# A change to a kernel

A Trainium2 kernel in raw Bass. Each change is traced through the code before it is run; then its result is given, and at the end why.

## The inputs

From the reference program:

~~~python
D_MODEL = 2048
BATCH = 1
SEQ = 256
DEPTH = 1
MEM_LEN = 256
A_HEADS = 6
A_HEAD_DIM = 128
A_KV_RANK = 256
IDX_HEADS = 16
IDX_DIM = 64
TOPK_MAX = 256
Q_BLOCK = 128
B_HEADS = 12
B_KV_HEADS = 2
B_HEAD_DIM = 64
WINDOW = 128
BAND_BLOCK = 128
C_HEADS = 4
C_HEAD_DIM = 128
NUM_BUCKETS = 32
MAX_DISTANCE = 128
EPS = 1e-6
A_WIDTH = A_HEADS * A_HEAD_DIM
B_WIDTH = B_HEADS * B_HEAD_DIM
B_KV_WIDTH = B_KV_HEADS * B_HEAD_DIM
C_WIDTH = C_HEADS * C_HEAD_DIM
N_BRANCH = 3
IN_SIZES = (A_WIDTH, A_KV_RANK, IDX_HEADS * IDX_DIM, IDX_DIM, IDX_HEADS, A_WIDTH,
            B_WIDTH, B_KV_WIDTH, B_KV_WIDTH, B_WIDTH,
            C_WIDTH, C_WIDTH,
            N_BRANCH * D_MODEL)
IN_COLS = sum(IN_SIZES)
N_META = 16
POOL_WIDTH = D_MODEL // 2
POOL_WINDOWS = (2, 4, 8, 16)
N_POOL_GROUPS = len(POOL_WINDOWS)
POOL_GROUP_DIM = POOL_WIDTH // N_POOL_GROUPS
CONV_WIDTH = D_MODEL // 2
CONV_KERNEL = 31
D_FF = 4 * D_MODEL
IN_COLS_2 = POOL_WIDTH + 2 * CONV_WIDTH + 2 * D_MODEL
def setup_inputs(seed=0):
    out = dict(first_inputs(seed))
    for name, value in second_inputs(seed + 1).items():
        if name != "x":
            out[name + "_2"] = value
    return out
def setup_inputs(seed=0):
    import zlib
    import numpy as np
    out = dict(_drawn_inputs(seed))
    spreads = {}
    factors = {'norm_g': 2.907,
     'kv_norm_g': 8.0,
     'idx_k_ln_g': 4.277,
     'idx_k_ln_b': 7.786,
     'q_norm_a': 8.0,
     'k_norm_a': 8.0,
     'q_norm_b': 8.0,
     'k_norm_b': 8.0,
     'sinks_b': 200.0,
     'mem_norm_g': 8.0,
     'q_norm_c': 8.0,
     'k_norm_c': 8.0,
     'gate_bias': 8.0,
     'b_dw_2': 200.0,
     'conv_ln_b_2': 200.0,
     'meta_2': 6.211,
     'g_pre_mix_2': 8.0,
     'pool_scale_2': 8.0,
     'conv_ln_g_2': 64.0,
     'g_post_mix_2': 8.0,
     'g_pre_mlp_2': 8.0,
     'g_post_mlp_2': 8.0}
    for name, (base, spread) in spreads.items():
        noise = np.random.default_rng([zlib.crc32(name.encode()), seed]).standard_normal(out[name].shape)
        drawn = base * np.exp(spread * noise) if base else spread * noise
        out[name] = __import__('jax').numpy.asarray(drawn.astype(out[name].dtype))
    for name, factor in factors.items():
        out[name] = (out[name] * factor).astype(out[name].dtype)
    return out
~~~

## The kernel

This version passes the check below. Parts that the changes do not touch are left out, as marked.

~~~python
import math
from contextlib import ExitStack
import numpy as np
import concourse.bass as bass
from concourse import mybir
F32 = mybir.dt.float32
F32R = mybir.dt.float32r
ALU = mybir.AluOpType
ACT = mybir.ActivationFunctionType
AX = mybir.AxisListType.X
P = 128
D = 2048
KT = D // P
T = 256
META = 16
# ... lines 16 to 30 left out
ROW = 512
SLAB = 4
STAGES = 8
COPIES = 16
PAIRS = 4
# ... lines 36 to 63 left out
class Chain:
    def __init__(self, eng, sem):
        self.eng, self.sem, self.n, self.term = eng, sem, 0, 0
    def __call__(self, ins):
        ins.then_inc(self.sem, 1)
        self.n += 1
        self.eng.wait_ge(self.sem, self.n + self.term)
    def put(self, ins):
        ins.then_inc(self.sem, 1)
        self.n += 1
def repeat(eng, count, unroll, body, chain=None, links=0):
# ... lines 75 to 94 left out
    def __init__(self, steps, parts, unroll, by_tile=0, in_turns=0):
        self.steps, self.parts, self.unroll, self.by_tile = steps, parts, unroll, by_tile
# ... lines 97 to 100 left out
        self.S = len(self.pieces)
    def place(self, slab0, group0):
        self.slab0, self.group0 = slab0, group0
# ... lines 104 to 111 left out
def build(nc, A, out):
    ctx = ExitStack()
    with ctx:
        ctx.enter_context(nc.sbuf_tensor("arena", [P, 53200], F32))
        BASE = 16512
        def at(name, kb, shape, dt=F32):
            return nc.alloc_sbuf_tensor_at(name, shape, dt, offset=BASE + int(kb * KB))
        def sem(name):
            return ctx.enter_context(nc.semaphore(name))
# ... lines 121 to 123 left out
        stage_rows = at("stage_rows", 0, [P, STAGES, 2, ROW])
        high_rows = at("high_rows", 32, [P, PAIRS, 2, ROW], F32R)
        low_rows = at("low_rows", 48, [P, PAIRS, 2, ROW], F32R)
# ... lines 127 to 136 left out
        Z = 85
# ... lines 138 to 176 left out
        x_rows = at("x_rows", Z + 106, [P, 2, D])
        meta_in = at("meta_in", Z + 68, [META, D])
        meta_t = at("meta_t", Z + 76, [P, KT, META])
# ... lines 180 to 196 left out
        mix_gain = at("mix_gain", Z + 32, [P, D])
        gain_rows = at("gain_rows", Z + 40, [P, D])
# ... lines 199 to 204 left out
        aux = ctx.enter_context(nc.psum_tensor("aux", [P, 4, 512], F32))
# ... lines 206 to 212 left out
        sinks = small[:, 56:68]
# ... lines 214 to 223 left out
        landed = [sem(f"landed{s}") for s in range(STAGES)]
        issued, high_done, split_done, used, acc_free = sem("issued"), sem("high_done"), sem("split_done"), sem("used"), sem("acc_free")
        act_link, dve_link, pool_link = sem("act_link"), sem("dve_link"), sem("pool_link")
        S = {}
        def s(name):
            if name not in S:
                S[name] = sem(name)
            return S[name]
        starts = bucket_starts()
        A = {n: (v[0] if v.shape[0] == 1 else v) for n, v in A.items()}
# ... lines 234 to 303 left out
        jobs = {}
# ... lines 305 to 313 left out
        for w, b, slabs, before in (("w_up_a", 0, 3, 0), ("w_up_c", 2, 2, 3), ("w_up_b", 1, 3, 5)):
# ... lines 315 to 329 left out
        for q in range(4):
# ... lines 331 to 335 left out
            order.append((f"w_down{q}", Job(4, [Part(A["w_down_2"], 0, [2] * 8, None, ("f_ready", 8 * q), cols=ROW, stride=ROW, row0=q * KT, rows=f_pair)], 2, LAST if q == 3 else 0)))
        slab0 = group0 = 0
        for name, job in order:
            slab0, group0 = job.place(slab0, group0)
# ... lines 340 to 351 stand in the diff
            sp.dma_start((stage_rows if p.by_rows else stage)[:, slot, 0:kt, 0:p.cols], src.rearrange("(k p) n -> p k n", p=P)).then_inc(landed[slot], 16)
        def round_high(act, job, i, u, idx):
            n, n_static = job.slab(i, u, idx)
            p, _, k, kt, _ = job.pieces[idx]
            slot, pr = n_static % STAGES, n_static % PAIRS
            act.wait_ge(landed[slot], 16 * (n_static // STAGES + 1) + i * (16 * (job.unroll * job.S // STAGES)))
            if job is jobs["w_up_first"] and idx < 3:
                act.activation(first_high[:, idx], stage_rows[:, slot], ACT.Copy).then_inc(high_done, 1)
                return
# ... lines 361 to 366 stand in the diff
            slot, pr = n_static % STAGES, n_static % PAIRS
# ... lines 368 to 373 stand in the diff
                              high[:, pr, 0:kt, 0:p.cols].bitcast(F32), ALU.subtract).then_inc(split_done, 1)
        def stream(eng, split, name, body=None, chain=None, links=0, beside=None, lead=None, hold=0, at_once=False):
            job = jobs[name]
            tail = -(-PAIRS // job.S)
            def step(i, u, known):
                for idx, (_, part, _, _, last) in enumerate(job.pieces):
                    ahead = u * job.S + idx + PAIRS
                    at = (i * job.unroll + u) * job.S + idx if lead or hold else 0
# ... lines 382 to 385 left out
                    if hold and at >= job.steps * job.S - hold:
                        pass
                    elif known:
                        n = job.slab0 + i * job.unroll * job.S + ahead
                        if n < len(stream_of_slabs):
                            j2, s2, idx2 = stream_of_slabs[n]
                            split(eng, j2, s2 // j2.unroll, s2 % j2.unroll, idx2)
                    else:
                        split(eng, job, i, ahead // job.S, ahead % job.S)
                    if last and body and not at_once:
                        body(i, u, part)
                    if beside:
                        beside((i * job.unroll + u) * job.S + idx)
            count = job.steps - tail
            looped = 0 if beside or count // job.unroll < 2 else count // job.unroll * job.unroll
# ... lines 401 to 404 left out
        def by_tile(pe, job, i, u, between):
            pieces = list(enumerate(job.pieces))[-job.by_tile:]
            for t in range(2):
                for idx, (p, part, k0, kt, _) in pieces:
                    n, n_static = job.slab(i, u, idx)
                    pr = n_static % PAIRS
                    _, bank, _ = job.group(i, u, part)
                    if t == 0:
# ... lines 413 to 415 left out
                        pe.wait_ge(split_done, STAGES + n + 1)
# ... lines 417 to 430 left out
        def first_by_tile(pe, job, between):
            g, bank, _ = job.group(0, 0, 0)
            pe.wait_ge(acc_free, g + 1)
            for t in range(2):
                for idx in range(4):
                    n, n_static = job.slab(0, 0, idx)
                    p, _, k0, kt, _ = job.pieces[idx]
                    if t == 0:
                        pe.wait_ge(split_done, STAGES + n + 1)
# ... lines 440 to 443 left out
                    high_src, low_src = (first_high[:, idx], first_low[:, idx]) if idx < 3 else (high_rows[:, n_static % PAIRS], low_rows[:, n_static % PAIRS])
# ... lines 445 to 452 left out
        def multiply(pe, job, i, u, beside=None, between=None, first_slab=None):
            for idx, (p, part, k0, kt, last) in enumerate(job.pieces):
                if job.by_tile and i * job.unroll + u == job.steps - 1 and idx >= job.S - job.by_tile:
                    if idx == job.S - job.by_tile:
                        by_tile(pe, job, i, u, between)
                    continue
                if job is jobs["w_up_first"] and idx < 4:
                    if idx == 0:
                        first_by_tile(pe, job, between)
                    continue
# ... lines 463 to 466 left out
                pr = n_static % PAIRS
                by_k = first_slab if idx < 2 else None
                if p.ready and not by_k:
                    name, before = p.ready
# ... lines 471 to 476 stand in the diff
                    first, final = k0 + k == 0, last and k == kt - 1
                    high, low = (v[:, pr, k, 0:p.cols] for v in ((high_rows, low_rows) if p.by_rows else (w_high, w_low)))
# ... lines 479 to 484 left out
                for j in range(0 if p.rows else p.cols // P):
                    bk = acc[:, 2 * bank + j, :]
                    def tile(w, k):
                        return w[:, pr, k, j * P:(j + 1) * P]
                    if p.width:
# ... lines 490 to 496 left out
                        continue
# ... lines 498 to 505 left out
                if beside:
                    beside((i * job.unroll + u) * job.S + idx)
        def group_done(eng, job, i, u, part=0):
            g, bank, last = job.group(i, u, part)
            eng.wait_ge(used, PAIRS + last + 1)
# ... lines 511 to 513 left out
        def fold(dve, dst, banks):
            return dve.tensor_reduce(dst, banks.rearrange("p j (h t) -> p j t h", h=2), AX, ALU.add)
        block = ctx.enter_context(nc.Block())
        @block.sync
        def _(sp):
# ... lines 519 to 525 stand in the diff
                if name == "mem_kv":
                    xr = x_of_rows
                    for n in range(job.S):
                        if n == 0:
                            sp.dma_start(mem_t[:, 0, :], A["mem_t"][:, 0, :]).then_inc(s("mem_in0"), 16)
                        if n < 2:
                            for k in range(2):
                                if (n, k) == (0, 1):
                                    sp.dma_start(mem_t[:, 1, :], A["mem_t"][:, 1, :]).then_inc(s("mem_in5"), 16)
                                sp.dma_start(stage_rows[:, n, k, :], A["w_mem_kv"][k * P:(k + 1) * P, n * ROW:(n + 1) * ROW]).then_inc(s(f"first_in{n}") if k == 0 else landed[n], 16)
                            sp.sem_inc(issued, 1)
                        else:
                            load_slab(sp, job, 0, 0, n)
                        for c, lo, hi in MEM_AFTER.get(n, ()):
                            sp.dma_start(mem_t[:, lo:hi, :], A["mem_t"][:, lo:hi, :]).then_inc(s(f"mem_in{c}"), 16)
                        if n in X_AFTER:
                            for c in X_AFTER[n]:
                                cols = slice(c * 512, (c + 1) * 512)
                                sp.dma_start(x_in[:, :, cols], xr[:, cols].rearrange("(t p) d -> p t d", p=P)).then_inc(s("x_in"), 16)
                        if n == 9:
# ... lines 546 to 551 stand in the diff
                t, r = e // 4, e % 4
                sp.wait_ge(s("rows_ready"), e + 1)
                sp.dma_start(out[0, t * P:(t + 1) * P, r * ROW:(r + 1) * ROW], y_rows[:, t, r * ROW:(r + 1) * ROW]).then_inc(s("stored"), 16)
            sp.wait_ge(s("stored"), 16 * 8)
        @block.gpsimd
        def _(pool):
# ... lines 558 to 576 left out
            for r in range(P // COPIES):
                first = r * COPIES
                pool.wait_ge(used, PAIRS + jobs["early"].slab0 + READ_AT + 2 * r)
# ... lines 580 to 588 left out
            for h in range(A_HEADS):
# ... lines 590 to 592 left out
                pool.tensor_tensor(mk[:, 0:P], toep[:, h, P:T], work[:, 0:P], ALU.add).then_inc(s("masked"), 1)
                pool.tensor_tensor(mk[:, P:3 * P], toep[:, h, :], work[:, P:3 * P], ALU.add).then_inc(s("masked"), 1)
# ... lines 595 to 603 left out
            def load_bias(n):
# ... lines 605 to 610 left out
                pool.dma_start(bias_ring[:, n % 2, :], A["gate_bias"][cols].partition_broadcast(P)).then_inc(s(f"bias_in{n % 2}"), 16)
# ... lines 612 to 615 left out
            for n in range(6):
                load_bias(n)
            gated(3, late[:, L_CQ:L_CQ + 4, :], L_CGATE, 4)
# ... lines 619 to 627 stand in the diff
            for g in range(4):
                pool.wait_ge(s("glu_sig"), g + 1)
                v = glu[:, 2 * g:2 * g + 2, TAPS - 1 - META:]
                pool.tensor_tensor(v, v, gate[:, g % 2, :].rearrange("p (a t) -> p a t", a=2), ALU.mult).then_inc(s("glu_done"), 1)
            for q, g in enumerate(POOL_ORDER):
# ... lines 633 to 637 left out
                for r in range(g + 1):
                    dst = window[:, r % 2, :].rearrange("p (a t) -> p a t", a=2)
                    link(pool.tensor_tensor(dst[:, :, 2 * reach - 1:TM], src[:, :, 2 * reach - 1:TM], src[:, :, reach - 1:TM - reach], ALU.add))
                    src = dst
# ... lines 642 to 650 stand in the diff
                pool.wait_ge(s("row_squared"), e + 1)
                pool.tensor_tensor(v, v, gain_rows[:, r * ROW:(r + 1) * ROW], ALU.mult).then_inc(s("y_scaled"), 1)
        @block.scalar
        def _(act):
# ... lines 655 to 666 left out
            def high_unit(pair, gain, q, first):
                act.wait_ge(s("turned_pe"), q + 1)
                for a in range(2):
                    k = 2 * q + a
                    act.activation(pair[:, k, 0, :], aux[:, q % 4, a * T:(a + 1) * T], ACT.Copy, scale=column(gain, k)).then_inc(s("pair_high"), 1)
            def high_mem(k):
                act.activation(mem_pair[:, k, 0, :], mem_t[:, k, :], ACT.Copy, scale=column("mem_norm_g", k)).then_inc(s("pair_high"), 1)
# ... lines 674 to 687 left out
            for n in range(2):
                act.wait_ge(s(f"first_in{n}"), 16)
                act.activation(high_rows[:, n, 0, :], stage_rows[:, n, 0, :], ACT.Copy).then_inc(s("first_high"), 1)
# ... lines 691 to 694 left out
                act.activation(high_rows[:, n, 1, :], stage_rows[:, n, 1, :], ACT.Copy).then_inc(high_done, 1)
# ... lines 696 to 698 left out
            def mem_evacuate(step, dst):
                banks, group = group_done(act, jobs["mem_kv"], 0, 0, step)
                act.wait_ge(acc_free, 2 + group)
                for t in range(2):
                    act.activation(dst[:, t, :], banks[:, t, :], ACT.Copy).then_inc(s("mem_rows"), 1)
                act.wait_ge(s("mem_rows"), 2 * step + 2)
# ... lines 705 to 708 left out
            def beside_mem(n):
# ... lines 710 to 712 left out
                if n == 7:
                    act.wait_ge(s("input_squared"), 1)
# ... lines 715 to 721 stand in the diff
                    for q in (2 * (n - 11), 2 * (n - 11) + 1):
                        high_unit(hT, "norm_g", q, 8)
# ... lines 724 to 734 left out
            def square_steps(name, n):
                i = stages(SQUARE_AT[name], n, 0)
                if i is None:
# ... lines 738 to 771 left out
            def head_steps(name, n):
                unit = stages(TURN_AT[name], n, 0)
                if unit is not None:
# ... lines 775 to 784 left out
                    act.activation(dst, turned_banks[:, 0:w], ACT.Copy).then_inc(s("probs_copied"), len(unit))
                for h in stages(LOGITS_AT[name], n, 1) or ():
# ... lines 787 to 798 left out
                    if kind == "B":
                        for t in range(2):
                            act.activation(esink[:, b, t:t + 1], sinks[:, c:c + 1], ACT.Exp, bias=negmax[:, b, t:t + 1]).then_inc(s("sink_exps"), 1)
            def turned_keys(dst, bank, gain, turned, count, done):
                act.wait_ge(s(turned), count)
                act.activation(dst, aux[:, bank, :].rearrange("p (a t) -> p a t", a=2), ACT.Copy, scale=gain).then_inc(s(done), 1)
            def beside_early(n):
# ... lines 806 to 819 left out
                if n == 17:
                    for a in range(2):
                        act.activation(ckv_pair[:, a, 0, :], early[:, E_CKV + a, :], ACT.Copy, scale=column("kv_norm_g", a)).then_inc(s("ckv_high"), 1)
# ... lines 823 to 825 left out
            def kv_body(i, u, part):
# ... lines 827 to 832 left out
                for t in range(2):
                    act.activation(kv_rows[:, t, r * ROW:(r + 1) * ROW], banks[:, t, :], ACT.Copy, scale=rs_col("ckv", t)).then_inc(s("kv_rows"), 1)
                act.wait_ge(s("kv_rows"), 2 * r + 2)
                act.sem_inc(acc_free, 1)
            def bkv_body(i, u, part):
                banks, group = group_done(act, jobs["bkv"], 0, 0)
                act.wait_ge(acc_free, 2 + group)
                for t in range(2):
                    act.activation(bkv[:, t, :], banks[:, t, 0:2 * P], ACT.Copy).then_inc(s("bkv_rows"), 1)
# ... lines 842 to 848 left out
            def beside_late(name):
                def steps(n):
# ... lines 851 to 868 left out
                    if n == 55:
                        act.wait_ge(s("bk_turned"), 1)
                        act.activation(kT_b[:], aux[:, 1, 0:T], ACT.Copy, scale=k_gain[:, 2:3]).then_inc(s("kb_ready"), 1)
# ... lines 872 to 883 left out
            def silu(name, first, steps, gates, rounds, n):
                r = {0: 0, 1: 1, 4: 2}.get(n, rounds)
                if r < rounds:
                    if r == 0:
                        act.wait_ge(s("gate_used"), steps)
                    silu_step(first + r, gates, r)
            def gate_groups(name, n0, split_before, beside):
                def body(i, u, part):
                    if part == 1:
                        return
                    r = i * jobs[name].unroll + u
# ... lines 895 to 903 left out
            def high_turned(pair, q, bank, turned_sem, done):
                act.wait_ge(s(turned_sem), q + 1)
                act.activation(pair[:, 2 * q:2 * q + 2, 0, :], aux[:, bank, :].rearrange("p (a t) -> p a t", a=2), ACT.Copy).then_inc(s(done), 1)
            def high_scaled(pair, q, bank, first_col, gain, turned_sem, done):
                act.wait_ge(s(turned_sem), q + 1)
                for a in range(2):
                    k = 2 * q + a
                    act.activation(pair[:, k, 0, first_col:first_col + T], aux[:, bank, a * T:(a + 1) * T], ACT.Copy,
                                   scale=column(gain, k)).then_inc(s(done), 1)
            def merged_high(name, n):
                r = MERGED_AT[name].get(n)
                if r is not None:
                    for q in (2 * r, 2 * r + 1):
                        high_turned(merged_pair, q, q % 2, "merged_turned", "merged_high")
            def beside_up_b(n):
# ... lines 919 to 925 stand in the diff
                            act.wait_ge(s("meta_squared"), r)
                        act.activation(rstd[0:META, 0:ROW], meta_in[:, r * ROW:(r + 1) * ROW], ACT.Square,
# ... lines 928 to 934 left out
            def residual_squares(n):
                r = SQUARES_AT.get(n)
                if r is None:
# ... lines 938 to 945 left out
            def residual_high(name, n):
                r = RESIDUAL_AT[name].get(n)
                if r is not None:
# ... lines 949 to 966 left out
            def d_high(name, n):
# ... lines 968 to 972 left out
                act.activation(d_pair[:, 2 * g:2 * g + 2, 0, :], tmp[:, q % 2, 0:2 * T].rearrange("p (a t) -> p a t", a=2), ACT.Copy).then_inc(s("d_high"), 1)
            rounding("glu_in", glu_body, beside_values)
            rounding("pools", beside=lambda n: d_high("pools", n))
            def layer_norm_steps(n):
# ... lines 977 to 986 left out
                if q is not None:
                    act.wait_ge(s("conv_scaled"), q + 1)
                    for k in (2 * q, 2 * q + 1):
                        act.activation(square[:, q % 2, (k % 2) * T:(k % 2 + 1) * T], conv[:, k, :], ACT.Sigmoid,
                                       bias=column("conv_ln_b_2", k), scale=column("conv_ln_g_2", k)).then_inc(s("conv_sig"), 1)
                        act.wait_ge(s("conv_sig"), k + 1)
                        act.activation(conv[:, k, :], conv[:, k, :], ACT.Identity,
                                       bias=column("conv_ln_b_2", k), scale=column("conv_ln_g_2", k)).then_inc(s("conv_affine"), 1)
            def conv_high(q):
# ... lines 996 to 998 left out
                act.activation(conv_pair[:, 2 * q:2 * q + 2, 0, :], conv[:, 2 * q:2 * q + 2, :], ACT.Copy).then_inc(s("conv_high"), 1)
            def sigmoid_rows(dst, banks, done, count):
                for t in range(2):
                    act.activation(dst[t], banks[:, t, :], ACT.Sigmoid, scale=rs_1[:, t:t + 1]).then_inc(s(done), 1)
                act.wait_ge(s(done), count)
                act.sem_inc(acc_free, 1)
            def gate_b_body(i, u, part):
                r = 4 * i + u
                banks, group = group_done(act, jobs["conv_gates"], i, u, part)
                if part == 1:
                    for a in range(2):
                        k = 2 * POOL_ORDER[r] + a
                        act.activation(y_pair[:, k, 0, :], banks[:, a, 0:T], ACT.Copy, scale=column("pool_scale_2", k)).then_inc(s("y_high"), 1)
# ... lines 1012 to 1045 left out
            def high_tile(q, t):
                for a in range(2):
                    k = 2 * q + a
                    act.activation(u2[:, k, 0, t * P:(t + 1) * P], aux[:, q, (2 * a + t) * P:(2 * a + t + 1) * P], ACT.Copy,
                                   scale=column("g_pre_mlp_2", k)).then_inc(s("u2_high"), 1)
# ... lines 1051 to 1112 left out
        def _(pe):
            def products(name, beside=None, between=None, first=None):
                job = jobs[name]
                if beside:
                    for step in range(job.steps):
                        multiply(pe, job, step // job.unroll, step % job.unroll, beside, between, None if step else first)
                    return
                repeat(pe, job.steps, job.unroll, lambda i, u: multiply(pe, job, i, u))
# ... lines 1121 to 1123 left out
            pe.sem_inc(used, PAIRS)
# ... lines 1125 to 1139 left out
            def first_products(n, k):
# ... lines 1141 to 1143 left out
                pe.wait_ge(split_done, STAGES + n + 1)
# ... lines 1145 to 1286 left out
            def beside_late(name):
                def steps(n):
# ... lines 1289 to 1402 left out
                    turn_tile(q, 0)
                    turn_tile(q, 1).then_inc(s("h2_turned"), 1)
            products("w_o_2", lambda n: mix_turn("w_o_2", n), turn_tile0)
# ... lines 1406 to 1412 stand in the diff
            dve.sem_inc(split_done, STAGES)
            dve.sem_inc(acc_free, 2)
            def bias_rows(eighth):
                dve.wait_ge(s("consts"), 3)
                for b in range(eighth * BUCKETS // 8, (eighth + 1) * BUCKETS // 8):
                    lo = T - starts[b + 1]
                    hi = T - starts[b]
                    mm = dve.tensor_scalar(brow[:, lo:hi], zrow[:, lo:hi], relT[:, b:b + 1], None, ALU.add)
# ... lines 1421 to 1423 left out
            def variance_of(r, src, inv_d, eps):
                dve.tensor_scalar(r, src, inv_d, eps, ALU.mult, ALU.add).then_inc(s("chain_var"), 1)
                dve.wait_ge(s("chain_root"), 8)
                link(dve.reciprocal(r, r))
            def chain_var(c, *parts):
                for kind, first, src, inv_d, eps in parts:
                    n = src.shape[-1]
                    link.put(dve.tensor_scalar(rs[:, RS[kind] + first:RS[kind] + first + n], src, inv_d, eps, ALU.mult, ALU.add))
# ... lines 1432 to 1460 left out
            def first_low_rows(n, k, done):
                dve.tensor_tensor(low_rows[:, n, k, :], stage_rows[:, n, k, :], high_rows[:, n, k, :].bitcast(F32), ALU.subtract).then_inc(done, 1)
# ... lines 1463 to 1469 left out
            first_low_rows(0, 1, split_done)
# ... lines 1471 to 1473 left out
            first_low_rows(1, 1, split_done)
# ... lines 1475 to 1479 left out
            def fold_into(name, dst, tile0=0, done=None):
                job = jobs[name]
                def body(i, u, part):
                    banks, group = group_done(dve, job, i, u)
                    g = i * job.unroll + u
# ... lines 1485 to 1490 left out
            def beside_mem(n):
                if n == 7:
                    dve.wait_ge(s("input_squared"), 2)
                    chain_var(0, ("x", 0, own("x", 2), 1.0 / D, EPS))
                    chain_inverse(0)
# ... lines 1496 to 1502 stand in the diff
                    for half in range(2):
                        dve.tensor_scalar(center[:, half * 64:half * 64 + 64], ident[0:64, 0:64], 1.0 / IDX_DIM, None, ALU.subtract).then_inc(s("center"), 1)
# ... lines 1505 to 1508 left out
            def ikw_body(i, u, part):
                banks, group = group_done(dve, jobs["ikw"], i, u)
                dve.wait_ge(acc_free, 2 + group)
                dve.tensor_reduce(ikw[:], banks[:, 0, :].rearrange("p (h t) -> p t h", h=2), AX, ALU.add).then_inc(acc_free, 1)
# ... lines 1513 to 1516 left out
            def index_steps(name, n):
# ... lines 1518 to 1520 left out
                for h in () if first is None else (first, first + 1):
# ... lines 1522 to 1524 left out
                    for t in range(2):
                        lo, hi = head_cols("A", t)
                        dve.scalar_tensor_tensor(out=score[:, lo:hi], in0=lg[:, h % 2, lo:hi], scalar=iw[:, t, h:h + 1], in1=score[:, lo:hi],
                                                 op0=ALU.mult, op1=ALU.add).then_inc(s("idx_added"), 1)
# ... lines 1529 to 1543 left out
            def head_logits(h):
# ... lines 1545 to 1547 left out
                products = aux[:, logits_bank(h), :]
# ... lines 1549 to 1553 left out
                for t in range(2):
                    lo, hi = head_cols(kind, t)
                    if kind == "A":
                        link.put(dve.scalar_tensor_tensor(out=l[:, lo:hi], in0=products[:, lo:hi], scalar=rs_col("aq", t * A_HEADS + c),
                                                          in1=bias_mask[b][:, lo:hi], op0=ALU.mult, op1=ALU.add))
                    elif kind == "B":
                        link.put(dve.scalar_tensor_tensor(out=l[:, lo:hi], in0=products[:, lo:hi], scalar=rs_col("bq", t * B_HEADS + c),
                                                          in1=toep[:, A_HEADS + c, T - (hi - lo):T], op0=ALU.mult, op1=ALU.add))
                if kind != "C":
                    dve.wait_ge(dve_link, link.n)
                for t in range(2):
                    lo, hi = head_cols(kind, t)
                    src = products[:, lo:hi] if kind == "C" else l[:, lo:hi]
                    link.put(dve.tensor_reduce(negmax[:, b, t:t + 1], src, AX, ALU.max))
# ... lines 1568 to 1574 stand in the diff
                    link(dve.scalar_tensor_tensor(out=negmax[:, b, :], in0=negmax[:, b, :], scalar=-1.0, in1=by_token, op0=ALU.mult, op1=ALU.mult))
                else:
                    link(dve.tensor_scalar(negmax[:, b, :], negmax[:, b, :], -1.0, None, ALU.mult))
# ... lines 1578 to 1581 left out
            def scale_probs(unit):
# ... lines 1583 to 1585 left out
                if HEADS[h0][0] == "B":
                    dve.wait_ge(s("sink_exps"), 2 * HEADS[last][1] + 2)
                    link(dve.tensor_tensor(denom[:, b0:b1, :], denom[:, b0:b1, :], esink[:, b0:b1, :], ALU.add))
# ... lines 1589 to 1616 left out
            def beside_early(n):
# ... lines 1618 to 1653 left out
                if n == 7:
                    dve.wait_ge(s("ik_products"), 3)
                    link(dve.scalar_tensor_tensor(out=ikn[:], in0=ikn[:], scalar=column("idx_k_ln_g"), in1=aux[:, 1, 0:T], op0=ALU.mult, op1=ALU.mult))
                    dve.tensor_scalar(ikn[:], ikn[:], column("idx_k_ln_b"), None, ALU.add).then_inc(s("ik_ready"), 1)
# ... lines 1658 to 1672 left out
            def beside_late(name):
                def steps(n):
# ... lines 1675 to 1724 left out
            def gated_product(name, n0, beside):
                job = jobs[name]
                def body(i, u, part):
# ... lines 1728 to 1731 left out
                    if part == 0:
# ... lines 1733 to 1735 left out
                        for t in range(2):
                            dve.tensor_tensor(tmp[:, t, 0:ROW], banks[:, t, :], bias_ring[:, n % 2, :], ALU.add).then_inc(s("gate_in"), 1)
# ... lines 1738 to 1752 left out
                    for t in range(2):
                        dve.tensor_tensor(merged[:, t, cols], merged[:, t, cols], gate[:, t, 0:ROW], ALU.add).then_inc(s("gate_used"), 1)
# ... lines 1755 to 1759 left out
            def merged_low(name, n):
                r = MERGED_AT[name].get(n - 1)
                if r is not None:
                    for q in (2 * r, 2 * r + 1):
                        low_turned(merged_pair, q, q % 2, "merged_high", "merged_ready")
            def beside_up_b(n):
                r = {3: 0, 4: 1, 6: 2}.get(n)
                if r is not None:
# ... lines 1768 to 1774 left out
            def wo_body(i, u, part):
                banks, _ = group_done(dve, jobs["w_o"], i, u)
# ... lines 1777 to 1783 stand in the diff
                dve.sem_inc(acc_free, 1)
            def residual_low(name, n):
                r = RESIDUAL_AT[name].get(n if name == "glu_in" else n - 1)
                if r is not None:
                    for q in (2 * r, 2 * r + 1):
                        low_scaled(uT, q, 2 + q % 2, META, "g_pre_mix_2", "u_high", 0)
# ... lines 1790 to 1796 stand in the diff
                    v = tmp[:, 0, 0:KT * META].rearrange("p (k t) -> p k t", k=KT)
                    link(dve.tensor_tensor(v, meta_t[:],
                                           params[:, g0:g0 + KT].unsqueeze(2).to_broadcast([P, KT, META]), ALU.mult))
# ... lines 1800 to 1802 left out
                if n == 31:
                    dve.wait_ge(s("h1_squared"), 8)
                    link(dve.tensor_reduce(rs_1, sums_1, AX, ALU.add))
                    dve.tensor_scalar(rs_1, rs_1, 1.0 / D, EPS, ALU.mult, ALU.add).then_inc(s("chain_var"), 1)
# ... lines 1807 to 1957 left out
            def conv_out_body(i, u, part):
# ... lines 1959 to 1966 left out
                for t in range(2):
                    dve.tensor_tensor(m[:, t, cols], m[:, t, cols], gate_b[:, t, cols], ALU.add).then_inc(s("m_rows"), 1)
            def mix_low(name, n):
                r = MIXED_AT[name].get(n - 1)
                if r is not None:
# ... lines 1972 to 1976 left out
            def gained(banks, r, t):
                cols = slice(r * ROW, (r + 1) * ROW)
                link.put(dve.tensor_tensor(mixed[:, t, cols], banks[:, t, :], mix_gain[:, cols], ALU.mult))
            def mixed_body(i, u, part):
                r = 2 * i + u
                if r == 3:
# ... lines 1983 to 1989 stand in the diff
                dve.wait_ge(dve_link, link.n)
                dve.sem_inc(acc_free, 1)
            _, last_bank, _ = jobs["w_o_2"].group(1, 1, 0)
            last_banks = acc[:, 2 * last_bank:2 * last_bank + 2, :]
            def add_mixed(r, t):
                v = h_rows[:, t, r * ROW:(r + 1) * ROW]
                dve.scalar_tensor_tensor(out=v, in0=mixed[:, t, r * ROW:(r + 1) * ROW], scalar=rs_2[:, t:t + 1], in1=v,
                                         op0=ALU.mult, op1=ALU.add).then_inc(s("h2_rows"), 1)
# ... lines 1998 to 2005 left out
            def last_mixed(n):
# ... lines 2007 to 2009 left out
                t = {28: 0, 31: 1}.get(n)
                if t is not None:
                    if t == 0:
# ... lines 2013 to 2015 left out
                        link(dve.tensor_reduce(rest_2, sums_2[:, :, 0:3], AX, ALU.add))
                        link(dve.tensor_scalar(rest_2, rest_2, 1.0 / D, EPS, ALU.mult, ALU.add))
                    dve.wait_ge(s("mix_squared"), 7 + t)
                    dve.tensor_scalar(rs_2[:, t:t + 1], sums_2[:, t, 3:4], 1.0 / D, rest_2[:, t:t + 1], ALU.mult, ALU.add).then_inc(s("chain_var"), 1)
# ... lines 2020 to 2054 left out
            def up_body(name, first=0):
                job = jobs[name]
                def body(i, u, part):
                    banks, _ = group_done(dve, job, i, u, part)
                    g = first + i * job.unroll + u + part
# ... lines 2060 to 2069 left out
            def down_body(q):
                job = jobs[f"w_down{q}"]
                def body(i, u, part):
                    r = i * job.unroll + u
# ... lines 2074 to 2077 left out
                    for t in range(2):
# ... lines 2079 to 2081 left out
                        else:
                            dve.tensor_tensor(v, banks[:, t, :], v, ALU.add).then_inc(s("down"), 1)
                    dve.wait_ge(s("down"), 8 * q + 2 * r + 2)
# ... lines 2085 to 2091 stand in the diff
                _, bank, _ = jobs["w_down3"].group(1, 1, 0)
                cols = slice(3 * ROW, 4 * ROW)
                for t in range(2):
# ... lines 2095 to 2099 left out
                    dve.tensor_tensor(v, acc[:, 2 * bank + t, :], v, ALU.add).then_inc(s("down"), 1)
                    dve.wait_ge(s("down"), 24 + 7 + t)
                    link.put(dve.tensor_tensor(tmp[:, t, 0:ROW], v, gain_rows[:, cols], ALU.mult))
                    dve.wait_ge(s("row_squared"), 7 + t)
                    dve.tensor_scalar(out_rs[:, t:t + 1], row_sums[:, t, 3:4], 1.0 / D, out_rest[:, t:t + 1], ALU.mult, ALU.add).then_inc(s("chain_var"), 1)
                    dve.wait_ge(s("chain_root"), 11 + t)
                    link(dve.reciprocal(out_rs[:, t:t + 1], out_rs[:, t:t + 1]))
                    for r in range(4):
# ... lines 2108 to 2110 left out
                        dve.scalar_tensor_tensor(out=v, in0=v if r < 3 else tmp[:, t, 0:ROW], scalar=out_rs[:, t:t + 1],
                                                 in1=h_rows[:, t, r * ROW:(r + 1) * ROW], op0=ALU.mult, op1=ALU.add).then_inc(s("rows_ready"), 1)
            splitting("w_up_first", first_body, beside=beside_first, at_once=True)
            for q in range(4):
                splitting(f"w_up{q}", up_body(f"w_up{q}", 0 if q else 2), 3, beside=None if q else beside_up0)
                splitting(f"w_down{q}", down_body(q))
                if q == 0:
                    dve.wait_ge(s("h2_squared"), 8)
                    link(dve.tensor_reduce(eps_3, sums_3, AX, ALU.add))
# ... lines 2120 to 2148 left out
~~~

## The check

Each version is built for the chip and then run in the instruction-level simulator with its race detector on. The run must end, and the outputs must be finite and agree with the reference within bounds. A version can fail by a data race, a semaphore race, a deadlock, NaN or inf, wrong values, a read of memory that it has not written, or a refusal by the build. The simulator fills memory that was never written with NaN and refuses most reads of bytes that still belong to an earlier tile.

## Change 1, to the kernel above

~~~diff
--- before.py
+++ after.py
@@ -340,12 +340,24 @@
             jobs[name] = job
         names = [name for name, _ in order]
         stream_of_slabs = [(job, step, idx) for _, job in order for step in range(job.steps) for idx in range(job.S)]
+        ADDED = {}
+        for q in range(3):
+            job = jobs[f"w_down{q}"]
+            for step in range(job.steps - 1):
+                for idx in range(1, job.S, 2):
+                    ADDED[job.slab0 + step * job.S + idx] = len(ADDED)
+        low_added = [sem(f"low_added{b}") for b in range(2)]
+        def wait_added(eng, n):
+            e = ADDED.get(n) if isinstance(n, int) else None
+            if e is not None:
+                eng.wait_ge(low_added[e % 2], 16 * (e // 2 + 1))
         def load_slab(sp, job, i, u, idx):
             step = i * job.unroll + u
             n, n_static = job.slab(i, u, idx)
             p, _, k, kt, _ = job.pieces[idx]
             slot = n_static % STAGES
             sp.wait_ge(split_done, n + 1)
+            wait_added(sp, n - STAGES if isinstance(n, int) else None)
             sp.sem_inc(issued, 1)
             rows = slice((p.row0 + k) * P, (p.row0 + k + kt) * P)
             src = p.w[rows, bass.ds(p.col0 + step * p.stride, p.cols)] if p.stride else p.w[POOL_ORDER[step], :, :]
@@ -361,6 +373,8 @@
             act.wait_ge(used, n + 1)
             src, high = (stage_rows, high_rows) if p.by_rows else (stage, w_high)
             act.activation(high[:, pr, 0:kt, 0:p.cols], src[:, slot, 0:kt, 0:p.cols], ACT.Copy).then_inc(high_done, 1)
+            if isinstance(n, int) and n in ADDED:
+                act.activation(low_rows[:, pr], stage_rows[:, slot], ACT.Copy, scale=-1.0).then_inc(s("low_negated"), 1)
         def subtract_low(dve, job, i, u, idx):
             n, n_static = job.slab(i, u, idx)
             p, _, k, kt, _ = job.pieces[idx]
@@ -368,6 +382,9 @@
             dve.wait_ge(high_done, n + 1)
             if job is jobs["w_up_first"] and idx < 3:
                 dve.tensor_tensor(first_low[:, idx], stage_rows[:, slot], first_high[:, idx].bitcast(F32), ALU.subtract).then_inc(split_done, 1)
+                return
+            if isinstance(n, int) and n in ADDED:
+                dve.sem_inc(split_done, 1)
                 return
             src, high, low = (stage_rows, high_rows, low_rows) if p.by_rows else (stage, w_high, w_low)
             dve.tensor_tensor(low[:, pr, 0:kt, 0:p.cols], src[:, slot, 0:kt, 0:p.cols],
@@ -471,6 +488,7 @@
                     pe.wait_ge(s(name), before + ((0 if p.stride else 2 * u) + k0 + kt + 1) // 2)
                 if not by_k:
                     pe.wait_ge(split_done, STAGES + n + 1)
+                    wait_added(pe, n)
                 for k in range(kt if p.rows else 0):
                     if by_k:
                         by_k(idx, k)
@@ -519,7 +537,7 @@
             def other_params():
                 sp.dma_start(params[:, N0:PARAMS], A["params"][:, N0:PARAMS]).then_inc(s("params_in"), 16)
                 sp.dma_start(relT[:], A["rel_bias_t"]).then_inc(s("params_in"), 16)
-                sp.dma_start(sinks, A["sinks_b"].partition_broadcast(P)).then_inc(s("sinks_in"), 16)
+                sp.dma_start(sinks, A["sinks_b"].partition_broadcast(P)).then_inc(s("params_in"), 16)
             x_of_rows = A["x"][0] if A["x"].shape[0] == 1 else A["x"]
             for name in names:
                 job = jobs[name]
@@ -546,6 +564,11 @@
                             other_params()
                     sp.wait_ge(s("pair_ready"), 8)
                     sp.dma_start(mem_in[:], A["mem"].rearrange("(t p) d -> p t d", p=P)).then_inc(s("mem_rows_in"), 16)
+                    continue
+                if name in ("w_down0", "w_down1", "w_down2"):
+                    for step in range(job.steps):
+                        for idx in range(job.S):
+                            load_slab(sp, job, step // job.unroll, step % job.unroll, idx)
                     continue
                 repeat(sp, job.steps, job.unroll, lambda i, u: [load_slab(sp, job, i, u, idx) for idx in range(job.S)])
             for e in range(8):
@@ -619,9 +642,9 @@
             for n in range(6, 10):
                 load_bias(n)
             pool.wait_ge(s("pv_copied"), len(HEADS))
-            pool.dma_start(meta_in[:], A["meta_2"]).then_inc(s("meta_in"), 16)
-            pool.dma_start(meta_t[:], A["meta_t"]).then_inc(s("meta_in"), 16)
-            pool.dma_start(x_rows[:], (A["x"][0] if A["x"].shape[0] == 1 else A["x"]).rearrange("(t p) d -> p t d", p=P)).then_inc(s("x_back"), 16)
+            pool.dma_start(meta_in[:], A["meta_2"]).then_inc(s("rows_back"), 16)
+            pool.dma_start(meta_t[:], A["meta_t"]).then_inc(s("rows_back"), 16)
+            pool.dma_start(x_rows[:], (A["x"][0] if A["x"].shape[0] == 1 else A["x"]).rearrange("(t p) d -> p t d", p=P)).then_inc(s("rows_back"), 16)
             gated(5, late[:, L_BQ:L_BQ + 6, :], L_BGATE, 6)
             for n in (10, 11):
                 load_bias(n)
@@ -642,9 +665,12 @@
                     reach *= 2
                 pool.sem_inc(s("windowed"), 1)
             pool.wait_ge(used, PAIRS + jobs["conv_out"].slab0)
-            pool.dma_start(mix_gain[:], A["g_post_mix_2"].partition_broadcast(P)).then_inc(s("mix_gain_in"), 16)
-            pool.dma_start(gain_rows[:], A["g_post_mlp_2"].partition_broadcast(P)).then_inc(s("gain_in"), 16)
-            pool.wait_ge(s("gain_in"), 16)
+            pool.dma_start(mix_gain[:], A["g_post_mix_2"].partition_broadcast(P)).then_inc(s("gains_in"), 16)
+            pool.dma_start(gain_rows[:], A["g_post_mlp_2"].partition_broadcast(P)).then_inc(s("gains_in"), 16)
+            pool.wait_ge(s("gains_in"), 32)
+            for n, e in ADDED.items():
+                pool.wait_ge(s("low_negated"), e + 1)
+                pool.dma_start(low_rows[:, n % PAIRS], stage_rows[:, n % STAGES].bitcast(F32R), accum_op=ALU.add).then_inc(low_added[e % 2], 16)
             for e in range(6):
                 r, t = e // 2, e % 2
                 v = y_rows[:, t, r * ROW:(r + 1) * ROW]
@@ -715,7 +741,7 @@
                     row_squares(x_in, "x", 1, "input_squared")
                     chain_root(0)
                 if n == 10:
-                    act.wait_ge(s("params_in"), 32)
+                    act.wait_ge(s("params_in"), 48)
                 if n == 14:
                     mem_evacuate(0, mk_rows)
                 if 11 <= n < 15:
@@ -919,7 +945,7 @@
                 silu("w_up_b", 5, 16, L_BGATE, 3, n)
                 merged_high("w_up_b", n)
                 if n == 34:
-                    act.wait_ge(s("meta_in"), 32)
+                    act.wait_ge(s("rows_back"), 48)
                     act.wait_ge(s("sums_set"), 1)
                     for r in range(4):
                         if r >= 1:
@@ -1406,7 +1432,7 @@
             products("w_up_first", lambda n: turn_h2(3) if n == 4 else None, turn_rest)
             for q in range(4):
                 products(f"w_up{q}", turn_f if q == 0 else None)
-                products(f"w_down{q}", (lambda n: None) if q == 3 else None)
+                products(f"w_down{q}", lambda n: None)
         @block.vector
         def _(dve):
             link = Chain(dve, dve_link)
@@ -1496,7 +1522,7 @@
                     for t in range(2):
                         dve.tensor_scalar(x_in[:, t, :], x_in[:, t, :], rs_col("x", t), None, ALU.mult).then_inc(s("x_scaled"), 1)
                 if n == 9:
-                    dve.wait_ge(s("params_in"), 32)
+                    dve.wait_ge(s("params_in"), 48)
                     for i, (a, b) in enumerate((("q_norm_a", "k_norm_a"), ("q_norm_c", "k_norm_c"), ("q_norm_b", "k_norm_b"))):
                         link(dve.tensor_tensor(k_gain[:, i:i + 1], column(a), column(b), ALU.mult))
                 if n == 12:
@@ -1568,7 +1594,7 @@
                 dve.wait_ge(dve_link, link.n)
                 if kind == "B":
                     if c == 0:
-                        dve.wait_ge(s("sinks_in"), 16)
+                        dve.wait_ge(s("params_in"), 48)
                     link(dve.tensor_scalar(negmax[:, b, :], negmax[:, b, :], sinks[:, c:c + 1], -1.0, ALU.max, ALU.mult))
                 elif kind == "C":
                     by_token = rs[:, RS["cq"] + c:RS["cq"] + c + C_HEADS + 1:C_HEADS]
@@ -1777,7 +1803,7 @@
                 r = 2 * i + u
                 cols = slice(r * ROW, (r + 1) * ROW)
                 if r == 0:
-                    dve.wait_ge(s("x_back"), 16)
+                    dve.wait_ge(s("rows_back"), 48)
                 for t in range(2):
                     dve.tensor_tensor(h_rows[:, t, cols], banks[:, t, :], x_rows[:, t, cols], ALU.add).then_inc(s("h1_rows"), 1)
                 dve.wait_ge(s("h1_rows"), 2 * r + 2)
@@ -1790,7 +1816,7 @@
             def beside_wo(n):
                 merged_low("w_o", n)
                 if n == META_AT + 1:
-                    dve.wait_ge(s("meta_in"), 32)
+                    dve.wait_ge(s("rows_back"), 48)
                     dve.wait_ge(s("merged_ready"), 8)
                     dve.wait_ge(s("meta_squared"), 4)
                     g0 = COL["g_pre_mix_2"]
@@ -1983,7 +2009,7 @@
                     return
                 banks, _ = group_done(dve, jobs["w_o_2"], i, u)
                 if r == 0:
-                    dve.wait_ge(s("mix_gain_in"), 16)
+                    dve.wait_ge(s("gains_in"), 32)
                 for t in range(2):
                     dve.wait_ge(s("mix_squared"), 2 * r + t + 1)
                     gained(banks, r, t)
@@ -2085,7 +2111,7 @@
                     dve.sem_inc(acc_free, 1)
                 return body
             def last_down():
-                dve.wait_ge(s("gain_in"), 16)
+                dve.wait_ge(s("gains_in"), 32)
                 dve.wait_ge(s("row_squared"), 6)
                 link(dve.tensor_reduce(out_rest, row_sums[:, :, 0:3], AX, ALU.add))
                 link(dve.scalar_tensor_tensor(out=out_rest, in0=out_rest, scalar=1.0 / D, in1=eps_3, op0=ALU.mult, op1=ALU.add))
~~~

### Trace

1. The hunks, in order.
- `ADDED` maps slabs of w_down0..2 (steps 0..2, odd idx) to e; `low_added[0..1]` and `wait_added` are new.
- `load_slab` adds a wait on slab n-8's add.
- `round_high` adds an ACT copy with scale -1 into `low_rows[:, pr]`, with `low_negated` += 1.
- `subtract_low` does `dve.sem_inc(split_done, 1)` instead of a subtraction for those slabs.
- `multiply` adds `wait_added(pe, n)`.
- `sinks_in` joins `params_in`, with waits at 48.
- SP loads w_down0..2 in static loops.
- `meta_in` and `x_back` become `rows_back` (48); `mix_gain_in` and `gain_in` become `gains_in` (32).
- Pool issues 36 accumulating DMAs from `stage_rows` into `low_rows`.
- PE runs w_down0..2 with a `beside`, hence statically.

2. Index arithmetic. The job has 4 steps and 8 pieces of `kt` 2. `range(job.steps - 1)` gives steps 0, 1, 2 and `range(1, job.S, 2)` gives 1, 3, 5, 7. That is 12 per job and 36 in all. With base b, e=0 is slab b+1, e=1 is b+3, e=2 is b+5, e=4 is b+9 and e=11 is b+23. The last step, b+24..b+31, holds none. Consecutive e are at least two slabs apart, so e and e+2 are at least four apart.

3. Are all users static, so that `isinstance(n, int)` holds on each engine? SP has explicit Python loops. PE has a truthy `beside` and takes the static branch of `products`. In `stream`, `tail = -(-4 // 8)` = 1, count = 3, and 3 // 2 = 1 < 2, so `looped = 0` for ACT and DVE. The preceding job's tail looks its next slabs up in `stream_of_slabs`, with Python integers. The slabs eight after the last ADDED one (b+31) are in the same job, so no looped w_up load misses a wait. This closes.

4. Arithmetic of the add. ACT writes -round(stage) as F32R and the DMA adds stage, giving stage - high, which is the value DVE formed. Shapes are [P, 2, 512] on both sides, and the source is bitcast to the destination's dtype. The Trainium skill (DMA: Bandwidth & Descriptors) allows accumulation only from GpSimd, and this is `pool.dma_start`. Each destination element is named once. Whether the builder takes F32R in an accumulating DMA is not shown.

5. Is `low_rows[:, pr]` free when ACT writes it? `act.wait_ge(used, n + 1)`, with `pe.sem_inc(used, PAIRS)` at the start, means slab n-4 has been multiplied. That multiplication waited for its own low part. The DMA follows `low_negated` e+1, so the ACT write has completed and, ACT being FIFO, so has the high copy. Stage data landed before ACT read it. The accumulate is alone on those bytes: PE waits for `low_added`, and SP waits for it before reloading the slot.

6. Can two DMAs in flight share a `low_added` semaphore? For e=0 and e=2, the second needs `low_negated` 3, from ACT on b+5. That is after `used` ≥ b+6, so slab b+1 has been multiplied, after `low_added[0]` ≥ 16. The first DMA is complete before the third is issued. Values 16, 32, ... 288 are each exact, and the larger gaps between jobs only help. This closes.

7. Is there a cycle? Pool in slab b+1 needs ACT only. ACT on b+5 needs PE on b+1, which needs that DMA. SP's load of b+9 needs DMA 0. Pool's later y scaling belongs to `row_squared` in w_down3, after the 36 DMAs. No cycle is seen.

8. Now `split_done`. For even slabs DVE issues `tensor_tensor(low[...]).then_inc(split_done, 1)`; for odd ADDED ones it does `dve.wait_ge(high_done, n + 1)` and `dve.sem_inc(split_done, 1)`. Does the increment for b+1 follow completion of b's subtraction? The second is a sequencer instruction. By the Trainium skill (PSUM — Partial Sum Buffer, engine vs sequencer instructions), the sequencer waits only for prior instructions to be dispatched, so such an increment can fire while they are in flight. The wait between them is on `high_done`, which ACT raises. ACT's high copy of b+1 needs `landed`, `used` ≥ b+2 and no DVE result of slab b, so it can be finished already.

9. Values for that case. With `split_done` at STAGES + b and the subtraction of b in flight, the bare increment makes STAGES + b + 1. PE's wait for slab b is exactly `pe.wait_ge(split_done, STAGES + n + 1)` with n = b. It passes, and PE reads `low_rows[:, b % 4]` while DVE writes it. Slab b is even, so `wait_added` adds nothing. SP's `sp.wait_ge(split_done, n + 1)` for slab b+8 likewise passes at b+9 and may overwrite the stage slot DVE is reading. A mid trip (b+10, b+11) and the last pair (b+22, b+23) are the same.

10. Could something printed still order it? Between the splits `stream` runs a body only at a group's last slab, and `beside` where one is given; lines 382 to 385 are left out. Their use of `at`, zero unless `lead` or `hold`, does not show a completion wait. Elsewhere the kernel puts a completion wait before such increments: `dve.wait_ge(dve_link, link.n)` or `dve.wait_ge(s("down"), ...)` before `dve.sem_inc(acc_free, 1)`, and `act.wait_ge(s("kv_rows"), ...)` likewise. The new increment has no counterpart. The suspicion stands.

11. Merged semaphores. `params_in` gets three DMAs, and all printed waits ask 48, the total. `rows_back` gets three and waits are 48 on ACT and DVE. `gains_in` gets two, and waits are 32 on Pool and DVE. No partial threshold is printed, so these close; left-out lines cannot be checked.

12. Weighing. The static unrolling, DMA parity and merged counts hold. The fault that stands is `split_done`, whose wait for an even slab can be met by either the subtraction's completion or the next slab's bare increment. It would be met at the first pair of w_down0, and the ambiguous increment precedes the data overlap it allows. A semaphore race is forecast. The remaining doubt is whether the simulator treats that sequencer increment as ordered behind DVE's work.

Verdict before the run: it fails with a semaphore race (chance of passing: 30 in 100).

### Result

The version failed with a semaphore race.

~~~text
SemaphoreRace: SP (I-1892) waits for semaphore $110 split_done >= 492, which can be met by DVE (I-19388) (incremented it to 492) and also by DVE (I-19390) (incremented it to 493): on hardware the wait may pass after either.
~~~

## Trying a fix

Steps 8 and 9 found it. SP's 492 guards loading slab 491 over slab 483; I-19388 is 483's subtraction, I-19390 slab 484's bare `dve.sem_inc(split_done, 1)`. That increment needs DVE to wait for the earlier subtraction's count, `STAGES + n`, which protects both SP and PE.

~~~diff
--- before.py
+++ after.py
@@ -385,4 +385,5 @@
                 return
             if isinstance(n, int) and n in ADDED:
+                dve.wait_ge(split_done, STAGES + n)
                 dve.sem_inc(split_done, 1)
                 return
~~~

For slab 484 DVE now waits for 492, so the increment to 493 follows the subtraction's completion. The same line covers all 36 slabs in `ADDED`. DVE waits only on its own earlier work, so no cycle arises, and no count changes. The remaining risk is a fault hidden behind this one: the accumulating DMA's F32R result, or a left-out wait on a merged semaphore. Chance of passing: 82 in 100.

The patched version passed the check.

The pass confirms that the message is gone and that nothing hidden behind it fails the check; the patched version was not run on a chip. The patch cures the fault: each bare increment now follows DVE's previous completion. It gives up the overlap in which DVE could pass an added slab with its earlier subtraction in flight. The accumulating DMAs and merged semaphores stay, and the printed lines show no second place to mend.

## Why change 1 failed

The rule is on the Trainium skill's PSUM page: the sequencer waits only for dispatch, so its increment is no completion signal. Before the change, each slab's `split_done` increment was attached to its own subtraction. A chip could be harmed: SP could overwrite a stage slot still being read, and PE could read an unfinished low part (not run).

The trace in hindsight. The forecast was right. Step 8 decided it by setting the attached increment against the bare one, and step 9 found both waits, PE's and SP's. Step 9 is false in "Slab b is even": slab 483, whose subtraction is the first increment of the message, has an even index in its job, so b is odd. Only the index is even, and the finding stands. Step 12's "first pair of w_down0" rests on a base that is not printed; the message names a count without the job. Step 10 left lines 382 to 385 open; the result shows that nothing there orders the two increments. Step 4 doubted the F32R accumulating DMA; the patched version keeps it and passed, so the build accepts it.

To carry over. When an engine instruction's attached increment is replaced for some items by a bare `sem_inc` on the same counter, check that the bare increment is ordered after the earlier increments of that counter or after the waits that count them. A wait of the engine for its own previous completion, as here, gives the first; a wait on another engine's semaphore gives it only where that semaphore's increment itself follows them.
